# A change to a kernel

A Trainium2 kernel in Tile. Each change is traced through the code before it is run; then its result is given, and at the end why.

## The inputs

From the reference program:

~~~python
D_MODEL = 2048
BATCH = 1
SEQ = 512
DEPTH = 1
CTX_LEN = 256
GRID_W = 64
HEAD_DIM = 128
ATT_W = (3 * D_MODEL) // 4
N_Q_HEADS = ATT_W // HEAD_DIM
N_KV_HEADS = 4
Q_PER_KV = N_Q_HEADS // N_KV_HEADS
KV_W = N_KV_HEADS * HEAD_DIM
FNET_W = D_MODEL // 4
N_FNET_GROUPS = 4
FNET_GROUP = FNET_W // N_FNET_GROUPS
ROPE_THETA = 10000.0
ROPE_AXIS_DIM = HEAD_DIM // 2
ROPE_NFREQ = ROPE_AXIS_DIM // 2
Q_BLOCK = 128
EPS = 1e-6
OFF_Q = 0
OFF_K = OFF_Q + ATT_W
OFF_V = OFF_K + KV_W
OFF_ZA = OFF_V + KV_W
OFF_UB = OFF_ZA + ATT_W
OFF_ZB = OFF_UB + FNET_W
OFF_GA = OFF_ZB + FNET_W
OFF_GB = OFF_GA + D_MODEL
IN_W = OFF_GB + D_MODEL
R_ZA = 0
R_UB = OFF_UB - OFF_ZA
R_ZB = OFF_ZB - OFF_ZA
R_GA = OFF_GA - OFF_ZA
R_GB = OFF_GB - OFF_ZA
kernel_name = "hybrid_gqa_fnet_gated_dit_block"
_drawn_inputs = setup_inputs
def setup_inputs(seed: int = 0) -> dict:
    key = jax.random.key(seed)
    ks = jax.random.split(key, 16)
    f32 = jnp.float32
    nrm = lambda k, shape, s: jax.random.normal(k, shape, f32) * s
    return {
        "x": nrm(ks[0], (BATCH, SEQ, D_MODEL), 1.0),
        "c": nrm(ks[1], (BATCH, D_MODEL), 1.0),
        "ctx": nrm(ks[2], (BATCH, CTX_LEN, D_MODEL), 1.0),
        "c_ctx": nrm(ks[3], (D_MODEL,), 1.0),
        "w_ada": nrm(ks[4], (DEPTH, D_MODEL, 3 * D_MODEL), D_MODEL ** -0.5),
        "b_ada": nrm(ks[5], (DEPTH, 3 * D_MODEL), 0.01),
        "norm_g": 1.0 + nrm(ks[6], (DEPTH, D_MODEL), 0.01),
        "w_in": nrm(ks[7], (DEPTH, D_MODEL, IN_W), D_MODEL ** -0.5),
        "q_norm_g": 1.0 + nrm(ks[8], (DEPTH, HEAD_DIM), 0.01),
        "k_norm_g": 1.0 + nrm(ks[9], (DEPTH, HEAD_DIM), 0.01),
        "w_proj_a": nrm(ks[10], (DEPTH, ATT_W, D_MODEL), ATT_W ** -0.5),
        "w_proj_b": nrm(ks[11], (DEPTH, FNET_W, D_MODEL), FNET_W ** -0.5),
        "w_out": nrm(ks[12], (DEPTH, D_MODEL, D_MODEL), D_MODEL ** -0.5),
        "final_g": 1.0 + nrm(ks[13], (D_MODEL,), 0.01),
    }
def setup_inputs(seed=0):
    import zlib
    import numpy as np
    out = dict(_drawn_inputs(seed))
    spreads = {}
    factors = {'ctx': 5.043,
     'b_ada': 8.0,
     'norm_g': 8.0,
     'q_norm_g': 8.0,
     'k_norm_g': 8.0,
     'final_g': 5.567}
    for name, (base, spread) in spreads.items():
        noise = np.random.default_rng([zlib.crc32(name.encode()), seed]).standard_normal(out[name].shape)
        drawn = base * np.exp(spread * noise) if base else spread * noise
        out[name] = __import__('jax').numpy.asarray(drawn.astype(out[name].dtype))
    for name, factor in factors.items():
        out[name] = (out[name] * factor).astype(out[name].dtype)
    return out
~~~

## The kernel

This version passes the check below. Parts that the changes do not touch are left out, as marked.

~~~python
from contextlib import ExitStack
import numpy as np
import concourse.bass as bass
import concourse.tile as tile
from concourse import mybir
from concourse._compat import with_exitstack
from concourse.masks import make_identity
F32 = mybir.dt.float32
F32R = mybir.dt.float32r
ACT = mybir.ActivationFunctionType
ALU = mybir.AluOpType
AX = mybir.AxisListType
PSUM = bass.MemoryType.PSUM
DRAM = bass.MemoryType.DRAM
P = 128
D = 2048
T = 512
C = 256
KK = D // P
HD = 128
NH = 12
NKV = 4
GQ = NH // NKV
NKEY = T + C
KT = NKEY // P
EPS = 1e-6
GRID = 64
THETA = 10000.0
O_Q, O_K, O_V, O_ZA, O_UB, O_ZB, O_GA, O_GB, IN_W = 0, 1536, 2048, 2560, 4096, 4608, 5120, 7168, 9216
# ... lines 30 to 36 stand in the diff
CHAIN = ((0, 0), (0, 1), (1, 1), (1, 0))
# ... lines 38 to 46 stand in the diff
    for kb, nk in GROUPS:
        per = 8 // nk
        new = [(kb, nk, t, min(per, NS - t)) for t in range(0, NS, per)]
        new += [(kb + i, min(2, nk), -1, 4) for i in range(0, nk, 2)]
        for p in new:
            cols = p[1] * p[3] * P
            r.append((off, cols) + p)
            off += cols * P
    return r
@with_exitstack
def block_kernel(ctx, tc, xT, ctxT, x, c_row, w_ss, w_gate, vecs, qkg, rope, dft_c, dft_s,
                 w_start, w_kv, w_m, w_g, w_pab, w_o, final_g, out):
    nc = tc.nc
    sb = lambda name, bufs=1, side="left": ctx.enter_context(tc.tile_pool(name=name, bufs=bufs, side=side))
    def region(name, side="left", **kw):
        st = ExitStack()
        return st, st.enter_context(tc.tile_pool(name=name, bufs=1, side=side, **kw))
    const = sb("const")
    hm = sb("hm", KK)
    wp = sb("wp")
# ... lines 67 to 69 left out
    dsc = ctx.enter_context(tc.tile_pool(name="dsc", bufs=1, space=DRAM))
    gs = dsc.tile([KK, P], F32, name="gs")
    b_d = dsc.tile([2, P, 2, T], F32, name="b_d")
    at_d = dsc.tile([NH // 2, P, 2, T], F32, name="at_d")
    f_d = dsc.tile([4, P, 8, 256], F32, name="f_d")
    g_d = dsc.tile([2, 2, 4, P, 1024], F32, name="g_d")
    pss, ps = region("ps", None, space=PSUM)
    cnt = [0]
    def uid(s):
        cnt[0] += 1
        return f"{s}{cnt[0]}"
    def bank(shape=(P, 512)):
        return ps.tile(list(shape), F32, tag="b1", bufs=4, name=uid("pb"))
    def bank2():
        return ps.tile([P, 1024], F32, tag="b2", bufs=2, name=uid("pd"))
    def split_from(src, hi, lo):
        nc.scalar.activation(hi, src, ACT.Copy)
        nc.vector.tensor_tensor(lo, src, hi.bitcast(F32), op=ALU.subtract)
# ... lines 88 to 90 left out
    class Piece:
        def __init__(self, key, src, cols, n, kind="wp", ch=None, stage=0, pc=0, nxt=None, more=(), dst=None):
            self.key, self.src, self.cols, self.n, self.kind = key, src, cols, n, kind
            self.ch, self.stage, self.pc, self.nxt, self.more, self.dst = ch, stage, pc, nxt, more, dst
            self.raw, self.others, self.out = None, [], None
            self.slots = (ch is None) + (0 if ADD_BY_DMA else len(more) + (ch is not None and stage > 0))
    def stream(*a, **k):
        todo.append(Piece(*a, **k))
    def raw_tile():
        return wp.tile([P, 1024], F32, tag="raw", bufs=RAW, name=uid("wr"))
    def add_part(t, src):
        nc.gpsimd.dma_start(t, src, accum_op=ALU.add)
    def start_load():
        e = todo[0]
        if sum(a.slots for a in ahead) + e.slots > RAW:
            return False
        if e.ch is not None and e.stage == 0 and (e.ch not in left or left[e.ch][e.pc]):
            return False
        todo.pop(0)
        parts = list(e.more)
        if e.ch is None:
            e.raw = raw_tile()[:, : e.cols]
            nc.sync.dma_start(e.raw, e.src)
        elif e.stage == 0:
            nc.sync.dma_start(chain[e.ch][e.pc], e.src)
            left[e.ch][e.pc] = 1
        elif not ADD_BY_DMA:
            parts = [e.src]
        for m in parts:
            if ADD_BY_DMA:
                add_part(e.raw, m)
            else:
                e.others.append(raw_tile())
                nc.sync.dma_start(e.others[-1], m)
        ahead.append(e)
# ... lines 126 to 130 left out
    def hl_tiles():
        nhl[0] += 1
        pool = hl[0] if hl and nhl[0] % 4 < 2 else wp
        return [pool.tile([P, 1024], F32R, tag=t, bufs=HL, name=uid("w" + t)) for t in ("hi", "lo")]
    def split_piece(e):
        if e.out is not None or e.kind == "raw":
            return
        src = e.raw if e.ch is None else chain[e.ch][e.pc]
        for m in e.others:
            nc.vector.tensor_tensor(src, src, m, op=ALU.add)
        hi, lo = e.dst() if e.dst else hl_tiles()
        hi, lo = hi[:, : e.cols], lo[:, : e.cols]
        split_from(src, hi, lo)
        if e.ch is not None:
            if e.nxt is None:
                left[e.ch][e.pc] = 0
            elif ADD_BY_DMA:
                add_part(src, e.nxt)
        r = lambda t: t.rearrange("p (n m) -> p n m", n=e.n)
        e.out = (r(hi), r(lo))
    def get(key):
        load_more()
        assert ahead[0].key == key, (ahead[0].key, key)
        for e in ahead[: HL * (1 + len(hl))]:
            split_piece(e)
        load_more()
        e = ahead.pop(0)
        return e.raw if e.kind == "raw" else e.out
    def mm3(o, ah, al, bh, bl, start, stop, cont=False):
        nc.tensor.matmul(o, ah, bh, start=start, stop=False, skip_group_check=cont)
        nc.tensor.matmul(o, ah, bl, start=False, stop=False, skip_group_check=cont)
        nc.tensor.matmul(o, al, bh, start=False, stop=stop, skip_group_check=cont)
# ... lines 163 to 174 left out
    nc.vector.tensor_scalar(bsc1, bada[:, KK : 2 * KK], 1.0, None, op0=ALU.add)
# ... lines 176 to 178 left out
    hhi = [None] * KK
    hlo = [None] * KK
    for p in start_pieces():
        stream(("start", p), w_start[p[0] : p[0] + P * p[1]].rearrange("(p c) -> p c", p=P), p[1], p[2 + 1])
    for q in range(2):
        stream(("dfts", q), dft_s[:, q], 1024, 2, "raw")
    stream(("dftc", 0), dft_c, 256, 1, "raw")
    for w, half in ((0, 0), (0, 1), (1, 1)):
        for pc in range(8):
            stream(("kv", w, half, pc), w_kv[w, pc], 1024, 2)
    def stream_m(i):
        for h in range(2):
            stream(("m", i, h), w_m[i, h], 1024, 8)
    stream_m(10)
    fills = []
    for h in range(NH):
        if h + 2 < NH:
            fills.append(h)
        if h + 1 < NH:
# ... lines 198 to 203 stand in the diff
            key = (name, g, pc)
            if isinstance(what, tuple):
                p = [w[a, b, pc] for a, b in what]
                stream(key, p[0], 1024, 2, more=p[1:])
            elif what == 0 and not begin:
                stream(key, w[0, 0, pc], 1024, 2)
            else:
# ... lines 211 to 234 stand in the diff
    part = ppool.tile([P, NS - 2, T], F32, name="part")
    vals = ppool.tile([P, 4, T], F32, name="vals")
    pt = lambda i: part[:, i, :] if i < NS - 2 else q01[:, i - NS + 2, :]
    pa, pap = region("pa", "right")
    xt = pap.tile([P, KK, T], F32, name="xt")
    def wada_load(kb, h):
        w = pap.tile([P, 8, 256], F32, tag="wada", bufs=4, name=uid("wa"))
        nc.sync.dma_start(w, w_ss[kb, :, 8 * h : 8 * h + 8, :])
        return w
    for a, n in XCH:
# ... lines 245 to 251 left out
    nc.vector.tensor_scalar(ce, ce, 1.0, None, op0=ALU.add)
    nc.vector.reciprocal(ce, ce)
    nc.vector.tensor_tensor(c2[:, :, 0:2].rearrange("p k j -> p j k"),
                            cvt.rearrange("p (j k) -> p j k", j=2),
                            ce.rearrange("p (j k) -> p j k", j=2), op=ALU.mult)
    def squares(srcs, n, r, new, run=None):
        acc = bank2()
        for q in range(0, KK, 2):
            a, b = new(), new()
            for t, src in zip((a, b), srcs(q)):
                nc.scalar.activation(t, src, ACT.Square)
            nc.vector.tensor_tensor(a, a, b, op=ALU.add)
            if run is None:
                nc.tensor.matmul(acc[:, :n], ones, a, start=q == 0, stop=q == KK - 2)
            elif q == 0:
                nc.vector.tensor_copy(run, a)
            else:
                nc.vector.tensor_tensor(run, run, a, op=ALU.add)
        if run is not None:
            nc.tensor.matmul(acc[:, :n], ones, run, start=True, stop=True)
# ... lines 272 to 274 left out
    while todo and len(ahead) < RAW - 1:
        start_load()
    def make_h(hi, lo, src, rr, kb, j, pool, n):
        tmp = pool.tile([P, n], F32, tag="htmp", bufs=2, name=uid("ht"))
        nc.vector.scalar_tensor_tensor(tmp, src, gain[:, kb, j : j + 1], rr, op0=ALU.mult, op1=ALU.mult)
        nc.scalar.activation(hi, tmp, ACT.Identity, bias=shift[:, kb, j : j + 1])
        nc.vector.scalar_tensor_tensor(lo, tmp, shift[:, kb, j : j + 1], hi.bitcast(F32),
                                       op0=ALU.add, op1=ALU.subtract)
    def matvec(acc, pieces):
        kk = 0
        for w in pieces:
            for k in range(w.shape[1]):
# ... lines 287 to 290 left out
    def columns(acc):
# ... lines 292 to 297 left out
        nc.vector.tensor_reduce(r, sp.rearrange("p (h g r) -> p h r g", h=2, g=4)[:, :, 0:2, :], axis=AX.X, op=ALU.add)
        return r
    def start_work():
        ends = {kb + nk for kb, nk in GROUPS}
        begins = {kb for kb, nk in GROUPS}
        def keep(dst, acc, first):
            if first:
                nc.scalar.copy(dst, acc)
            else:
                nc.vector.tensor_tensor(dst, acc, dst, op=ALU.add)
        vacc = None
        for p in start_pieces():
            kb, nk, t, nt = p[2:]
            wh, wl = get(("start", p))
            if t >= 0:
                for i in range(nt):
                    acc = bank()
                    c = slice(P * i, P * i + P)
                    for k in range(nk):
                        mm3(acc, wh[:, k, c], wl[:, k, c], hhi[kb + k], hlo[kb + k], k == 0, k == nk - 1)
# ... lines 318 to 331 left out
        acc = bank2()
        matvec(acc, [wada.pop((kb, h), None) or wada_load(kb, h) for h in range(2)])
# ... lines 334 to 341 left out
    done = 0
    for kb in range(KK):
        if kb:
            modulation(kb)
        if kb % 2 == 0:
            pair = [hm.tile([P, 2, T], F32R, tag="h", name=uid(n)) for n in ("hh", "hl")]
        hhi[kb], hlo[kb] = (t[:, kb % 2, :] for t in pair)
# ... lines 349 to 355 left out
    for _ in work:
# ... lines 357 to 363 left out
        nc.vector.tensor_tensor(dst, z, e, op=ALU.mult)
# ... lines 365 to 384 left out
    raw = get(("dftc", 0))
# ... lines 386 to 388 left out
    AH = {}
    def channels(g):
        ah = fnp.tile([P, 4, 256], F32R, tag="ah", bufs=2, name=uid("ah"))
        al = fnp.tile([P, 4, 256], F32R, tag="al", bufs=2, name=uid("al"))
# ... lines 393 to 400 left out
    def positions(g):
        ah, al = AH.pop(g)
        acc = bank()
# ... lines 404 to 414 left out
    crs, crp = region("cr", "right")
# ... lines 416 to 431 left out
    squares(ct_load, C, rc, lambda: crp.tile([P, C], F32, tag="sq", bufs=4, name=uid("sq")),
            crp.tile([P, C], F32, name="run"))
# ... lines 434 to 460 left out
    def head_rstd(src, pool):
        sq = pool.tile([P, 4, HD], F32, tag="sq", bufs=1, name=uid("sq"))
        nc.scalar.activation(sq, src, ACT.Square)
        ss = pool.tile([P, 4], F32, tag="ss", bufs=2, name=uid("ss"))
        nc.vector.tensor_reduce(ss, sq, axis=AX.X, op=ALU.add)
# ... lines 466 to 468 left out
    def key_rows(acc, t):
        rr = head_rstd(acc, krp)
        kn = krp.tile([P, 4, HD], F32, tag="kn", bufs=1, name=uid("kn"))
        if t < 4:
            cosb = ropek[:, 0, t, None, :].broadcast_to([P, 4, HD])
            nc.vector.tensor_tensor(kn, acc, cosb, op=ALU.mult)
            t2 = krp.tile([P, 4, HD], F32, tag="sq", bufs=1, name=uid("t2"))
            r5 = lambda v: v.rearrange("p h (a f j) -> p h a f j", a=2, f=2)
            for f in range(2):
                sinb = ropek[:, 1, t, None, :].broadcast_to([P, 4, HD])
                nc.vector.tensor_tensor(r5(t2)[:, :, :, f, :], r5(acc)[:, :, :, 1 - f, :],
                                        r5(sinb)[:, :, :, f, :], op=ALU.mult)
            nc.vector.tensor_tensor(kn, kn, t2, op=ALU.add)
        else:
            nc.vector.tensor_tensor(kn, acc, gt[:, None, 0, :].broadcast_to([P, 4, HD]), op=ALU.mult)
        nc.vector.tensor_tensor(kn, kn, rr[:, :, None].broadcast_to([P, 4, HD]), op=ALU.mult)
        return kn
    def key_turn(kn, t):
        s = slice(t * P, (t + 1) * P)
        tp = bank()
# ... lines 489 to 492 left out
    for which, half in ((0, 0), (0, 1), (1, 1)):
        toks = range(3 * half, 3 * half + 3) if which == 0 else (4, 5)
        b = bank2()
        accs = [b[:, :512], b[:, 512:], bank()]
        for pc in range(8):
            wh, wl = get(("kv", which, half, pc))
            if half == 0:
                context_rows(2 * pc)
            for k in range(2):
                kk = 2 * pc + k
                for a, t in zip(accs, toks):
                    s = slice(t * P, (t + 1) * P) if t < 4 else slice((t - 4) * P, (t - 3) * P)
                    xh, xl = (hhi[kk][:, s], hlo[kk][:, s]) if t < 4 else (hch[:, kk, s], hcl[:, kk, s])
                    mm3(a, xh, xl, wh[:, k, :], wl[:, k, :], kk == 0, kk == KK - 1)
            if keys and pc in (1, 3, 5):
                a, t = keys.pop(0)
# ... lines 509 to 511 left out
        for a, t in zip(accs, toks):
            a = a.rearrange("p (h d) -> p h d", h=4)
            s = slice(t * P, (t + 1) * P)
            if which == 1:
                split_from(a, kvh[:, :, 1, s], kvl[:, :, 1, s])
            else:
                keys.append((a, t))
        if keys:
            kn = key_rows(*keys[0])
    kr.close()
    cp.close()
    ats_, atp = region("atp")
    ropeq = atp.tile([P, 2, 4, HD], F32, name="ropeq")
    gq = atp.tile([P, 2, HD], F32, tag="sq", bufs=1, name="gq")
    nc.scalar.dma_start(ropeq, rope)
    nc.scalar.dma_start(gq, qkg[:, 0:2, :])
    for a in range(2):
        nc.vector.scalar_tensor_tensor(ropeq[:, a], ropeq[:, a], HD ** -0.5,
                                       gq[:, None, a, :].broadcast_to([P, 4, HD]), op0=ALU.mult, op1=ALU.mult)
    later = []
    qs, zs = {}, {}
    def q_first(h, qe):
        tp = bank()
# ... lines 535 to 539 left out
        nc.vector.tensor_tensor(qn, v, ropeq[:, 0], op=ALU.mult)
        t2 = atp.tile([P, 4, HD], F32, tag="sq", bufs=1, name=uid("t2"))
        r4 = lambda w: w.rearrange("p t (a f j) -> p (t a) f j", a=2, f=2)
        nc.vector.tensor_tensor(r4(t2), r4(v)[:, :, ::-1, :], r4(ropeq[:, 1]), op=ALU.mult)
        nc.vector.tensor_tensor(qn, qn, t2, op=ALU.add)
        nc.vector.tensor_tensor(qn, qn, rr[:, :, None].broadcast_to([P, 4, HD]), op=ALU.mult)
        later.append([14, lambda: q_second(h, qn)])
    def q_second(h, qn):
        tq = bank()
        for t in range(4):
            nc.tensor.transpose(tq[:, t * P : (t + 1) * P], qn[:, t, :], ident)
        qh = atp.tile([P, T], F32R, tag="qh", bufs=2, name=uid("qh"))
        ql = atp.tile([P, T], F32R, tag="ql", bufs=2, name=uid("ql"))
        split_from(tq, qh, ql)
        qs[h] = qh, ql
    def q_done(h, acc):
        qe = atp.tile([P, T], F32, tag="qn", bufs=1, name=uid("qe"))
        nc.scalar.copy(qe, acc)
        later.append([4, lambda: q_first(h, qe)])
    def z_done(h, acc):
# ... lines 560 to 565 stand in the diff
            yield from mtile(i, acc)
            if i < 10:
# ... lines 568 to 573 stand in the diff
            next(fl, None)
            for e in later:
                e[0] -= 1
            while later and later[0][0] <= 0:
                later.pop(0)[1]()
    q_first(0, q01[:, 0, :])
    acc = bank()
    for n, _ in enumerate(mtile(10, acc)):
        pass
    z_done(0, acc)
    fill(4)
    later.pop(0)[1]()
    q_first(1, q01[:, 1, :])
    fill(4)
    later.pop(0)[1]()
    def form_row(j):
        hs = []
        for kb in (j, j + 8):
            t = atp.tile([P, T], F32, tag="hs", bufs=2, name=uid("hs"))
            nc.vector.tensor_tensor(t, hhi[kb].bitcast(F32), hlo[kb].bitcast(F32), op=ALU.add)
            hs.append(t)
        a11, a21, a12, a22 = hs[0][:, :256], hs[0][:, 256:], hs[1][:, :256], hs[1][:, 256:]
        f = atp.tile([P, 4, 256], F32, tag="f4", bufs=1, name=uid("f4"))
        nc.vector.tensor_tensor(f[:, 0, :], a21, a22, op=ALU.subtract)
        nc.vector.tensor_tensor(f[:, 2, :], a11, a21, op=ALU.subtract)
        nc.vector.tensor_tensor(f[:, 1, :], f[:, 2, :], a22, op=ALU.add)
        nc.vector.tensor_tensor(f[:, 3, :], a12, f[:, 1, :], op=ALU.subtract)
        nc.gpsimd.dma_start(f_d[:, :, j, :].rearrange("f p c -> p f c"), f)
    ats, probs, pts = {}, {}, {}
    NSTEP = 4 * NH
    def scores(i):
# ... lines 605 to 607 left out
        s = slice(t * P, (t + 1) * P)
        sc = bank2()
        for a, b in ((0, 512), (512, 768)):
            mm3(sc[:, a:b], qh[:, s], ql[:, s], kvh[:, g, 0, a:b], kvl[:, g, 0, a:b], True, True)
        mx = atp.tile([P, 4], F32, tag="mx", bufs=2, name=uid("mx"))
        nc.vector.tensor_reduce(mx[:, 0:1], sc[:, :NKEY], axis=AX.X, op=ALU.max, negate=True)
# ... lines 614 to 616 left out
        nc.vector.tensor_scalar(p, p, mx[:, 2:3], None, op0=ALU.mult)
        probs[i] = p
    def turn(i):
        p = probs.pop(i)
# ... lines 621 to 627 left out
        c = slice((i % 2) * P, (i % 2) * P + P)
        split_from(tp[:, :NKEY].rearrange("p (k q) -> p k q", k=KT), a[:, :, c], b[:, :, c])
    def values(half):
        h = half // 2
        g = h // GQ
        pth, ptl = pts.pop(half)
        av = bank()
        for k in range(KT):
            s = slice(k * P, (k + 1) * P)
            mm3(av[:, :256], kvh[:, g, 1, s], kvl[:, g, 1, s], pth[:, k, :], ptl[:, k, :], k == 0, k == KT - 1)
        if half % 2 == 0:
            ats[h] = atp.tile([P, T], F32, tag="at", bufs=2, name=uid("at"))
        c = slice(256 * (half % 2), 256 * (half % 2) + 256)
        nc.vector.tensor_tensor(ats[h][:, c], av[:, :256], zs[h][:, c], op=ALU.mult)
        if half % 2 == 1:
            nc.gpsimd.dma_start(at_d[h // 2, :, h % 2, :], ats[h])
# ... lines 644 to 646 left out
        fill(4)
        if i % 2 == 1 and i >= 3:
            values((i - 3) // 2)
        if 1 <= i <= NSTEP:
            turn(i - 1)
        if i % 5 == 4 and i // 5 < 8:
            form_row(i // 5)
        fill(4 - i % 2)
    fill(64)
# ... lines 656 to 665 stand in the diff
        return pool.tile([P] + list(shape), dt, tag="h" if pool is hm else "f", bufs=KK, name=uid("s"))
    def begin_chain(i, pool, srcs=None):
        chain[i] = [pool.tile([P, 1024], F32, name=f"R{i}{pc}") for pc in range(4)]
        left[i] = [0] * 4
        for pc in range(4 if srcs is not None else 0):
            nc.sync.dma_start(chain[i][pc], srcs[CHAIN[0][0], CHAIN[0][1], pc])
            left[i][pc] = 1
            if ADD_BY_DMA:
                add_part(chain[i][pc], srcs[CHAIN[1][0], CHAIN[1][1], pc])
# ... lines 675 to 761 stand in the diff
    gs_, gp = region("gp", "right", reuse_waits="tile")
    gparts = gp.tile([P, 2 * KK], F32, name="gparts")
    crow = [None]
    def gate_piece(q):
        if q % KK == 0:
# ... lines 767 to 773 stand in the diff
        w = get(("gate", q))
        nc.vector.scalar_tensor_tensor(w, w, 1.0, crow[0], op0=ALU.mult, op1=ALU.mult, accum_out=gparts[:, q : q + 1])
        if q == 2 * KK - 1:
            nc.vector.tensor_tensor(gcol, gparts[:, :KK], gparts[:, KK:], op=ALU.add)
            nc.vector.tensor_tensor(gcol, gcol, bada[:, 2 * KK :], op=ALU.add)
# ... lines 779 to 785 stand in the diff
        tp = pair(tag)
        for b in range(2):
            for t in range(4):
                c = slice((2 * i + b) * P, (2 * i + b + 1) * P)
                nc.tensor.transpose(tp[:, b, t * P : (t + 1) * P], merged[j, t // 2][:, t % 2, c], ident)
        if i == 0:
            raws[j] = [slot(pool, (4, 256)) for _ in range(2)]
        for h in range(2):
            nc.scalar.copy(raws[j][h][:, 2 * i : 2 * i + 2, :], tp[:, :, 256 * h : 256 * h + 256])
    def form(name, h):
        (a11, a21), (a12, a22) = raws[h], raws.get(h + 2, (None, None))
        if name in ("Z5", "S2"):
            comb[name, h] = slot(hm, (4, 256))
        if name == "Z5":
            nc.vector.tensor_tensor(comb[name, h], a21, a22, op=ALU.subtract)
            nc.vector.tensor_tensor(a21, a11, a21, op=ALU.subtract)
        elif name == "S2":
            nc.vector.tensor_tensor(comb[name, h], a21, a22, op=ALU.add)
# ... lines 804 to 810 stand in the diff
            accs = [pair("x" if which else "y") for _ in range(2)]
            if not which:
                ga = [load_gate(0, h, j) for h in range(2)]
            for pc in pcs:
# ... lines 815 to 822 stand in the diff
                    for k in range(2):
                        mm3(accs[t // 2][:, t % 2, :], sh[:, k, s], sl[:, k, s], wh[:, k, :], wl[:, k, :],
                            pc == pcs[0] and k == 0, pc == pcs[-1] and k == 1)
                if not which:
                    job()
            for h in range(2):
                if which:
                    nc.vector.tensor_tensor(gb[h], accs[h], gb[h], op=ALU.mult)
                else:
                    nc.vector.tensor_tensor(ga[h], accs[h], ga[h], op=ALU.mult)
                    nc.vector.tensor_tensor(gb[h], ga[h], gb[h], op=ALU.add)
                    merged[j, h] = gb[h]
        for i in range(2):
            jobs.append(lambda j=j, i=i, n=n: turn_merged(j, i, *(("y", fm) if n == 3 else ("x", hm))))
        if n == 1:
            jobs += [lambda m=m: form(m, 0) for m in ("A11", "A12", "Z5")]
# ... lines 839 to 855 stand in the diff
        for i in range(2):
            squares_of(t[:, i, :], 2 * half + i, j)
        nc.vector.tensor_tensor(t, t, row(fgs, j), op=ALU.mult)
    def out_done(g, half, c, v, t):
        j = 2 * g + c
# ... lines 861 to 873 stand in the diff
        nc.scalar.activation(r[:, 1:2], r[:, 0:1], ACT.Sqrt, bias=eps_t[:, 0:1], scale=1.0 / D)
        nc.vector.reciprocal(r[:, 1:2], r[:, 1:2])
        return r[:, 1:2]
    def store(t, j, q=None):
        (q or nc.sync).dma_start(out[t * P : (t + 1) * P, 512 * j : 512 * j + 512], o[t // 2, j][:, t % 2, :])
    def scale_early(t):
        r = rms(t)
        for j in range(4):
# ... lines 882 to 915 stand in the diff
    groups[1].run("P2")
    groups[0].run("Q5")
    groups[1].run("Q5")
    jobs += [lambda: form("S3", 0), lambda: form("S3", 1)]
    groups[0].run("Q6")
    groups[1].run("Q6")
    jobs += [lambda: form("S4", 0), lambda: form("S4", 1)]
    groups[0].run("P7")
    groups[1].run("P7")
    jobs += [lambda: form("A22", 0), lambda: form("A22", 1)]
    groups[0].run("Q3")
    groups[1].run("Q3")
# ... lines 928 to 935 stand in the diff
    groups[1].run("Q4")
    while jobs:
        job()
    opst.close()
def _constants():
    pos = np.arange(T)
    inv = (THETA ** (-np.arange(32, dtype=np.float64) / 32)).astype(np.float32)
    ang = np.stack([(pos // GRID).astype(np.float32)[:, None] * inv,
                    (pos % GRID).astype(np.float32)[:, None] * inv], axis=1)
# ... lines 945 to 955 left out
def _layout(x, c, ctx, c_ctx, w_ada, b_ada, norm_g, w_in, q_norm_g, k_norm_g, w_proj_a, w_proj_b, w_out, final_g):
    A = lambda v: np.ascontiguousarray(v)
    x, ctx, w_ada, w_in = (np.asarray(v)[0] for v in (x, ctx, w_ada, w_in))
    w_pa, w_pb, w_o = (np.asarray(v)[0] for v in (w_proj_a, w_proj_b, w_out))
# ... lines 960 to 963 left out
    d["ctxT"] = A(ctx.T.reshape(KK, P, C).transpose(1, 0, 2))
    wk = w_ada.reshape(KK, P, 3, KK, P)
    d["w_ss"] = A(wk[:, :, :2].transpose(3, 1, 0, 2, 4).reshape(KK, P, KK, 2 * P))
    d["w_gate"] = A(w_ada[:, 2 * D :].reshape(2, 1024, KK, P).transpose(0, 2, 3, 1).reshape(2 * KK, P, 1024))
# ... lines 968 to 974 left out
    d["qkg"] = A(np.broadcast_to(rows[None], (P, 4, HD)))
# ... lines 976 to 978 left out
    d["w_start"] = A(np.concatenate(
        [(cols(kb, nk, O_V, 512) if t < 0 else np.concatenate([cols(kb, nk, o, P) for o in START[t : t + nt]], axis=2)).reshape(-1)
         for _, _, kb, nk, t, nt in start_pieces()]))
# ... lines 982 to 986 left out
    def chunks(w):
        w = w.reshape(8, 2, P, -1, 512).transpose(3, 0, 2, 1, 4)
        return w.reshape(w.shape[0], 8, P, 1024)
# ... lines 990 to 992 left out
    d["w_o"] = blocks(w_o)
    d["x"] = A(x.reshape(2, 2, P, 4, 512).transpose(0, 3, 2, 1, 4))
    d["final_g"] = A(np.asarray(final_g)[None])
    return d
def kernel(**inputs):
    import concourse.bacc as bacc
    from concourse.bass_utils import run_bass_kernel_spmd
    arrays = _layout(**inputs)
    nc = bacc.Bacc("TRN2", target_bir_lowering=False, num_devices=1, dynamic_dma_scratch_size=8192)
    aps = {k: nc.dram_tensor(f"in_{k}", v.shape, mybir.dt.from_np(v.dtype), kind="ExternalInput").ap()
# ... lines 1003 to 1008 left out
~~~

## The check

Each version is built for the chip and then run in the instruction-level simulator with its race detector on. The run must end, and the outputs must be finite and agree with the reference within bounds. A version can fail by a data race, a semaphore race, a deadlock, NaN or inf, wrong values, a read of memory that it has not written, or a refusal by the build. The simulator fills memory that was never written with NaN and refuses most reads of bytes that still belong to an earlier tile. Tile gives a tile its slot at its first write; tiles of one tag take their slots in the order in which the code first writes them, while other ready work may be reordered; a deadlock over slots is found when the kernel is built.

## Change 1, to the kernel above

~~~diff
--- before.py
+++ after.py
@@ -30,7 +30,7 @@
 START = [O_UB + P * i for i in range(4)] + [O_ZB + P * i for i in range(4)] + [O_Q, O_Q + P]
 NS = len(START)
 GROUPS = [(0, 1), (1, 1), (2, 2), (4, 4), (8, 4), (12, 4)]
-RAW = 4
+RAW = 5
 HL = 2
 ADD_BY_DMA = True
 FORMS = ("Z5", "S2", "S3", "S4")
@@ -38,9 +38,15 @@
 PRODUCTS = (("P1", "A11", 0, "a"), ("Q5", "Z5", 1, "b"), ("P2", "A12", ((1, 0),), "a"), ("Q6", "S2", 2, "b"),
             ("P7", "S3", ((0, 1), (1, 1)), "c"), ("Q3", "S4", ((1, 1),), "b"), ("Q4", "A22", 3, "c"))
 ONE_GROUP = ("P1", "Q5", "P2", "Q6", "P7", "Q3", "Q4")
+FIRST_GROUP = ("P1", "P2", "P7", "Q5", "Q6", "Q3", "Q4")
 TWO_GROUPS = ("P1", "P2", "Q5", "Q6", "P7", "Q3", "Q4")
 CHUNKS = (0, 2, 1, 3)
 BRANCH_A, BRANCH_B = (0, 1, 2, 3, 4, 5), (6, 7)
+def n_gates(piece):
+    return 0 if piece < 4 else 2 if piece % 6 == 2 else 1
+def between(g, name, pc):
+    f = {"P2": "S3", "P7": "Z5", "Q5": "S2", "Q6": "S4"}.get(name)
+    return [("form", f, pc - 1)] if f and g == 0 and pc in (1, 2) else []
 XCH = [(0, 4), (4, 4), (8, 4), (12, 2), (14, 2)]
 def start_pieces():
     off, r = 0, []
@@ -198,6 +204,7 @@
             fills.append(11 + h)
     for i in fills:
         stream_m(i)
+    tiles = lambda: [slot(fm, (1024,), F32R) for _ in range(2)]
     def stream_product(name, g, w, ch, begin=True):
         what = next(p[2] for p in PRODUCTS if p[0] == name)
         for pc in range(4):
@@ -211,24 +218,31 @@
                 src = w[CHAIN[what][0], CHAIN[what][1], pc]
                 nxt = w[CHAIN[what + 1][0], CHAIN[what + 1][1], pc] if what < 3 else None
                 stream(key, src, 1024, 2, ch=ch, stage=what, pc=pc, nxt=nxt)
+            for f in between(g, name, pc):
+                stream(f, f_d[FORMS.index(f[1]), :, 4 * f[2] : 4 * f[2] + 4, :].rearrange("p j c -> p (j c)"), 1024, 4,
+                       dst=tiles)
     for g in range(4):
-        for name in ONE_GROUP:
+        for name in FIRST_GROUP if g == 0 else ONE_GROUP:
             stream_product(name, g, w_g[g], 0, g > 0)
     S = {}
-    def source(i):
-        src = b_d[i - 6] if i >= 6 else at_d[i]
-        stream(("src", i), src.rearrange("p n m -> p (n m)"), 1024, 2, dst=lambda: [slot(fm, (1024,), F32R) for _ in range(2)])
-    nq = 0
+    nq = piece = 0
     for n, j in enumerate(CHUNKS):
         for pc in BRANCH_B + BRANCH_A:
             if n == 0:
-                source(pc)
+                src = b_d[pc - 6] if pc >= 6 else at_d[pc]
+                stream(("src", pc), src.rearrange("p n m -> p (n m)"), 1024, 2, dst=tiles)
             stream(("pab", j, pc), w_pab[j, pc], 1024, 2)
-            stream(("gate", nq), w_gate[nq], 1024, 1, "raw")
-            nq += 1
+            for _ in range(n_gates(piece)):
+                stream(("gate", nq), w_gate[nq], 1024, 1, "raw")
+                nq += 1
+            piece += 1
+    parts_of_x = {("P2", 0): [(0, 0)], ("P2", 1): [(0, 2)], ("P7", 0): [(1, 1)], ("P7", 1): [(1, 3)],
+                  ("Q3", 0): [(0, 1)], ("Q3", 1): [(0, 3)], ("Q4", 0): [(1, 0), (1, 2)]}
     for name in TWO_GROUPS:
         for g in range(2):
             stream_product(name, 4 + g, w_o[g], g, g == 0)
+            for half, j in parts_of_x.get((name, g), ()):
+                stream(("x", half, j), x[half, j].rearrange("p t c -> p (t c)"), 1024, 1, "raw")
     bbst, bbpool = region("bb", "right")
     bb = bbpool.tile([P, 4, T], F32, name="bb")
     pst, ppool = region("part", "right")
@@ -560,6 +574,92 @@
         z = atp.tile([P, T], F32, tag="z", bufs=2, name=uid("z"))
         silu_into(z, acc, atp)
         zs[h] = z
+    def pair(tag):
+        return ps2.tile([P, 2, 512], F32, tag=tag, bufs=2, name=uid(tag))
+    forms = {"A11": [(hhi[j][:, :256], hlo[j][:, :256]) for j in range(8)],
+             "A12": [(hhi[j + 8][:, :256], hlo[j + 8][:, :256]) for j in range(8)],
+             "A22": [(hhi[j + 8][:, 256:], hlo[j + 8][:, 256:]) for j in range(8)]}
+    jobs = []
+    def job():
+        if jobs:
+            jobs.pop(0)()
+    class Group:
+        def __init__(self, g, forms, new, done, tags, last=None):
+            self.g, self.forms, self.new, self.done, self.tags, self.last = g, forms, new, done, tags, last
+            self.acc, self.V = {}, None
+        def mm(self, a, form, j, t, w, start, stop, cont=False):
+            s = slice(t * P, (t + 1) * P)
+            ah, al = self.forms[form][j]
+            mm3(a[t] if isinstance(a, list) else a[:, t, :], ah[:, s], al[:, s], w[0][:, j % 2, :], w[1][:, j % 2, :],
+                start, stop, cont)
+        def steps(self, name, a):
+            form = next(f for n, f, _, c in PRODUCTS if n == name)
+            for pc in range(4):
+                w = get((name, self.g, pc))
+                for k in range(2):
+                    for t in range(2):
+                        self.mm(a, form, 2 * pc + k, t, w, pc == 0 and k == 0, pc == 3 and k == 1)
+                        yield
+        def run(self, name):
+            form, which = next((f, c) for n, f, _, c in PRODUCTS if n == name)
+            alone = isinstance(self.acc.get(which), list)
+            start = alone or which not in self.acc
+            if start:
+                self.acc[which] = pair(self.tags[which])
+            a = self.acc[which]
+            if name == "Q4" and self.last:
+                return self.finish(a, form)
+            for pc in range(4):
+                w = get((name, self.g, pc))
+                for k in range(2):
+                    for t in range(2):
+                        self.mm(a, form, 2 * pc + k, t, w, start and pc == 0 and k == 0,
+                                pc == 3 and k == 1, cont=not start)
+                for key in between(self.g, name, pc):
+                    self.forms[key[1]][4 * key[2] : 4 * key[2] + 4] = rows4(*get(key))
+                job()
+            sub = lambda o, x, y: nc.vector.tensor_tensor(o, x, y, op=ALU.subtract)
+            if name == "P1":
+                self.X = self.new()
+                nc.scalar.copy(self.X, a)
+            elif name == "Q5":
+                self.Y = self.new()
+                nc.scalar.copy(self.Y, a)
+            elif name == "P2":
+                t = None
+                if alone:
+                    t = self.new()
+                    nc.vector.tensor_tensor(t, a, self.X, op=ALU.add)
+                self.done(0, 0, t if alone else a, t)
+            elif name == "Q6":
+                self.V = self.new()
+                sub(self.V, a, self.X)
+                sub(self.Y, self.V, self.Y)
+            if name in ("P7", "Q6") and self.V is not None and "c" in self.acc:
+                sub(self.V, self.V, self.acc["c"])
+                self.done(1, 1, self.V, self.V)
+            if name == "Q3":
+                sub(self.X, a, self.X)
+                self.done(0, 1, self.X, self.X)
+            elif name == "Q4":
+                sub(self.Y, a, self.Y)
+                self.done(1, 0, self.Y, self.Y)
+        def finish(self, a, form):
+            w = []
+            for t in range(2):
+                for j in range(8):
+                    if len(w) <= j // 2:
+                        w.append(get(("Q4", self.g, j // 2)))
+                        job()
+                        job()
+                    self.mm(a, form, j, t, w[j // 2], False, j == 7, cont=True)
+                self.last(self.Y, a, t)
+    def gate_done(half, c, v, t):
+        t = new_ev() if t is None else t
+        g = group.g
+        nc.scalar.activation(t, v, ACT.Sigmoid)
+        nc.scalar.dma_start(g_d[g // 2, half, 2 * (g % 2) + c], t.rearrange("p t c -> p (t c)"))
+    first = Group(0, forms, lambda: new_ev(), gate_done, {"a": "x", "b": "y", "c": "x"})
     def filler():
         for i in fills:
             acc = bank()
@@ -568,6 +668,8 @@
                 q_done(i + 2, acc)
             else:
                 z_done(i - 10, acc)
+        first.acc["a"] = [bank() for _ in range(2)]
+        yield from first.steps("P1", first.acc["a"])
     fl = filler()
     def fill(n):
         for _ in range(n):
@@ -656,10 +758,6 @@
     ats_.close()
     kvs.close()
     bst.close()
-    pss.close()
-    ps2 = ctx.enter_context(tc.tile_pool(name="ps2", bufs=1, space=PSUM, reuse_waits="tile"))
-    def pair(tag):
-        return ps2.tile([P, 2, 512], F32, tag=tag, bufs=2, name=uid(tag))
     fm = ctx.enter_context(tc.tile_pool(name="fm", bufs=1, reuse_waits="tile"))
     rp = ctx.enter_context(tc.tile_pool(name="rp", bufs=1, reuse_waits="tile"))
     def slot(pool, shape, dt=F32):
@@ -675,87 +773,22 @@
     begin_chain(0, rp, w_g[0])
     evs, evp = region("evp", "right", reuse_waits="tile")
     hl.append(evp)
+    new_ev = lambda: evp.tile([P, 2, 512], F32, tag="ev", bufs=4, name=uid("ev"))
     rows4 = lambda hi, lo: [(hi[:, j, :], lo[:, j, :]) for j in range(4)]
     def split_form(src, pool):
         hi, lo = slot(pool, (4, 256), F32R), slot(pool, (4, 256), F32R)
         split_from(src, hi, lo)
         return rows4(hi, lo)
-    forms = {"A11": [(hhi[j][:, :256], hlo[j][:, :256]) for j in range(8)],
-             "A12": [(hhi[j + 8][:, :256], hlo[j + 8][:, :256]) for j in range(8)],
-             "A22": [(hhi[j + 8][:, 256:], hlo[j + 8][:, 256:]) for j in range(8)]}
-    new_ev = lambda: evp.tile([P, 2, 512], F32, tag="ev", bufs=4, name=uid("ev"))
-    for i, name in enumerate(FORMS):
-        forms[name] = []
-        for h in range(2):
-            raw = new_ev().rearrange("p t c -> p (t c)")
-            nc.scalar.dma_start(raw, f_d[i, :, 4 * h : 4 * h + 4, :].rearrange("p j c -> p (j c)"))
-            forms[name] += split_form(raw.rearrange("p (j c) -> p j c", j=4), fm)
-    jobs = []
-    def job():
-        if jobs:
-            jobs.pop(0)()
-    class Group:
-        def __init__(self, g, forms, new, done, tags, last=None):
-            self.g, self.forms, self.new, self.done, self.tags, self.last = g, forms, new, done, tags, last
-            self.acc = {}
-        def mm(self, a, form, j, t, w, start, stop, c=slice(0, 512), cont=False):
-            s = slice(t * P, (t + 1) * P)
-            ah, al = self.forms[form][j]
-            mm3(a[:, t, c], ah[:, s], al[:, s], w[0][:, j % 2, c], w[1][:, j % 2, c], start, stop, cont)
-        def run(self, name):
-            form, which = next((f, c) for n, f, _, c in PRODUCTS if n == name)
-            start = which not in self.acc
-            if start:
-                self.acc[which] = pair(self.tags[which])
-            a = self.acc[which]
-            if name == "Q4" and self.last:
-                return self.finish(a, form)
-            for pc in range(4):
-                w = get((name, self.g, pc))
-                for k in range(2):
-                    for t in range(2):
-                        self.mm(a, form, 2 * pc + k, t, w, start and pc == 0 and k == 0,
-                                pc == 3 and k == 1, cont=not start)
-                job()
-            sub = lambda o, x, y: nc.vector.tensor_tensor(o, x, y, op=ALU.subtract)
-            if name == "P1":
-                self.X = self.new()
-                nc.scalar.copy(self.X, a)
-            elif name == "Q5":
-                self.Y = self.new()
-                nc.scalar.copy(self.Y, a)
-            elif name == "P2":
-                self.done(0, 0, a, None)
-            elif name == "Q6":
-                self.V = self.new()
-                sub(self.V, a, self.X)
-                sub(self.Y, self.V, self.Y)
-            elif name == "P7":
-                sub(self.V, self.V, a)
-                self.done(1, 1, self.V, self.V)
-            elif name == "Q3":
-                sub(self.X, a, self.X)
-                self.done(0, 1, self.X, self.X)
-            else:
-                sub(self.Y, a, self.Y)
-                self.done(1, 0, self.Y, self.Y)
-        def finish(self, a, form):
-            w = []
-            for t, lo, hi in ((0, 0, 512), (1, 0, 256), (1, 256, 512)):
-                for j in range(8):
-                    if len(w) <= j // 2:
-                        w.append(get(("Q4", self.g, j // 2)))
-                        job()
-                        job()
-                    self.mm(a, form, j, t, w[j // 2], False, j == 7, slice(lo, hi), cont=True)
-                self.last(self.Y, a, t, lo, hi)
+    for f in FORMS:
+        forms[f] = [None] * 8
+    first.X = new_ev()
+    for t in range(2):
+        nc.scalar.copy(first.X[:, t, :], first.acc["a"][t])
+    pss.close()
+    ps2 = ctx.enter_context(tc.tile_pool(name="ps2", bufs=1, space=PSUM, reuse_waits="tile"))
     for g in range(4):
-        def gate_done(half, c, v, t, g=g):
-            t = new_ev() if t is None else t
-            nc.scalar.activation(t, v, ACT.Sigmoid)
-            nc.scalar.dma_start(g_d[g // 2, half, 2 * (g % 2) + c], t.rearrange("p t c -> p (t c)"))
-        group = Group(g, forms, new_ev, gate_done, {"a": "x", "b": "y", "c": "x"})
-        for name in ONE_GROUP:
+        group = first if g == 0 else Group(g, forms, new_ev, gate_done, {"a": "x", "b": "y", "c": "x"})
+        for name in FIRST_GROUP[1:] if g == 0 else ONE_GROUP:
             group.run(name)
     hl.pop()
     evs.close()
@@ -767,7 +800,7 @@
             row = gp.tile([P, 1024], F32, tag="crow", bufs=1, name=uid("cr"))
             half = q // KK
             nc.gpsimd.dma_start(row, c_row[:, 1024 * half : 1024 * half + 1024].broadcast_to([P, 1024]))
-            e = gp.tile([P, 1024], F32, tag="ga", bufs=2, name=uid("sg"))
+            e = gp.tile([P, 1024], F32, tag="crs", bufs=1, name=uid("sg"))
             nc.scalar.activation(e, row, ACT.Sigmoid)
             nc.vector.tensor_tensor(row, row, e, op=ALU.mult)
             crow[0] = row
@@ -779,7 +812,7 @@
             nc.gpsimd.dma_start(gs.rearrange("k p -> p k"), gcol)
     def load_gate(which, half, j):
         t = gp.tile([P, 2, 512], F32, tag="gb" if which else "ga", bufs=4 if which else 2, name=uid("g"))
-        nc.scalar.dma_start(t, g_d[which, half, j].rearrange("p (t c) -> p t c", t=2))
+        nc.gpsimd.dma_start(t, g_d[which, half, j].rearrange("p (t c) -> p t c", t=2))
         return t
     raws, merged, mf, comb = {}, {}, {n: [None] * 8 for n in ("A11", "A12", "A22") + FORMS}, {}
     def turn_merged(j, i, tag, pool):
@@ -804,7 +837,7 @@
             nc.vector.tensor_tensor(a12, a12, comb[name, h], op=ALU.subtract)
         src = {"A11": a11, "A12": a12, "A22": a22, "S3": a21, "S4": a12}.get(name)
         mf[name][4 * h : 4 * h + 4] = split_form(comb[name, h] if src is None else src, hm)
-    nq = 0
+    nq = piece = 0
     for n, j in enumerate(CHUNKS):
         gb = [load_gate(1, h, j) for h in range(2)]
         for pcs, which in ((BRANCH_B, 1), (BRANCH_A, 0)):
@@ -815,8 +848,10 @@
                 if n == 0:
                     S[pc] = get(("src", pc))
                 wh, wl = get(("pab", j, pc))
-                gate_piece(nq)
-                nq += 1
+                for _ in range(n_gates(piece)):
+                    gate_piece(nq)
+                    nq += 1
+                piece += 1
                 sh, sl = S[pc]
                 for t in range(4):
                     s = slice(t * P, (t + 1) * P)
@@ -839,17 +874,18 @@
         elif n == 2:
             jobs.append(lambda: form("A11", 1))
     o, gates, fgs = {}, [], []
-    for g in range(2):
-        for l, src in ((gates, gs.rearrange("(o k) p -> o (k p)", o=1)), (fgs, final_g)):
-            t = slot(fm, (2, 512))
-            nc.scalar.dma_start(t, src[:, 1024 * g : 1024 * g + 1024].broadcast_to([P, 1024]))
-            l.append(t)
+    def load_rows():
+        for g in range(2):
+            for l, src in ((gates, gs.rearrange("(o k) p -> o (k p)", o=1)), (fgs, final_g)):
+                t = slot(fm, (2, 512))
+                nc.scalar.dma_start(t, src[:, 1024 * g : 1024 * g + 1024].broadcast_to([P, 1024]))
+                l.append(t)
     row = lambda l, j: l[j // 2][:, j % 2, None, :].broadcast_to([P, 2, 512])
     ssq = const.tile([P, 4, 5], F32, name="ssq")
     nc.vector.memset(ssq, 0.0)
     new_o = lambda: slot(fm, (2, 512))
     def squares_of(v, t, i):
-        tmp = wp.tile([P, 1024], F32, tag="raw", bufs=RAW, name=uid("sq"))[:, : v.shape[-1]]
+        tmp = slot(fm, (1024,))[:, : v.shape[-1]]
         nc.scalar.activation(tmp, v, ACT.Square, accum_out=ssq[:, t, i : i + 1])
     def finish_chunk(half, j):
         t = o[half, j]
@@ -861,13 +897,10 @@
         t = new_o() if t is None else t
         nc.vector.tensor_tensor(t, v, row(gates, j), op=ALU.mult)
         o[half, j] = t
-        if ADD_BY_DMA:
-            nc.gpsimd.dma_start(t, x[half, j], accum_op=ALU.add)
-        else:
-            xs = slot(fm, (2, 512))
-            nc.gpsimd.dma_start(xs, x[half, j])
-            nc.vector.tensor_tensor(t, t, xs, op=ALU.add)
-        jobs.extend([lambda: None] * 2 + [lambda: finish_chunk(half, j)])
+        nc.vector.tensor_tensor(t, t, get_x(half, j), op=ALU.add)
+        jobs.extend([lambda: finish_chunk(half, j)])
+    def get_x(half, j):
+        return get(("x", half, j)).rearrange("p (t c) -> p t c", t=2)
     def rms(t):
         r = const.tile([P, 2], F32, tag="r", bufs=4, name=uid("r"))
         nc.vector.tensor_reduce(r[:, 0:1], ssq[:, t, :], axis=AX.X, op=ALU.add)
@@ -882,34 +915,33 @@
             v = o[t // 2, j][:, t % 2, :]
             nc.scalar.mul(v, v, r)
             store(t, j)
-    def last(Y, a, t, lo, hi):
+    def last(Y, a, t):
         while jobs:
             job()
-        j, tok = 2, 2 + t
-        v = Y[:, t, lo:hi]
-        tmp = wp.tile([P, 1024], F32, tag="raw", bufs=RAW, name=uid("lt"))[:, : hi - lo]
-        nc.vector.tensor_tensor(tmp, a[:, t, lo:hi], gates[1][:, 0, lo:hi], op=ALU.mult)
-        nc.vector.tensor_tensor(v, tmp, v, op=ALU.add)
-        squares_of(v, tok, j if lo == 0 else 4)
-        if hi == 512:
-            r = rms(tok)
-            part = lambda i: o[1, i][:, t, :]
-            nc.vector.tensor_scalar(part(0), part(0), r, None, op0=ALU.mult)
-            store(tok, 0)
-            nc.scalar.mul(part(3), part(3), r)
-            nc.vector.tensor_scalar(part(1), part(1), r, None, op0=ALU.mult)
-            store(tok, 1)
-            store(tok, 3, nc.scalar)
-            nc.vector.scalar_tensor_tensor(part(2), part(2), r, fgs[1][:, 0, :], op0=ALU.mult, op1=ALU.mult)
-            store(tok, 2)
+        tok = 2 + t
+        tmp = slot(fm, (2, 512))[:, 0, :]
+        for lo, i in ((0, 2), (256, 4)):
+            c = slice(lo, lo + 256)
+            nc.vector.tensor_tensor(tmp[:, c], a[:, t, c], gates[1][:, 0, c], op=ALU.mult)
+            nc.vector.tensor_tensor(Y[:, t, c], tmp[:, c], Y[:, t, c], op=ALU.add)
+            squares_of(Y[:, t, c], tok, i)
+        r = rms(tok)
+        part = lambda i: o[1, i][:, t, :]
+        nc.vector.tensor_scalar(part(0), part(0), r, None, op0=ALU.mult)
+        store(tok, 0)
+        nc.scalar.mul(part(3), part(3), r)
+        nc.vector.tensor_scalar(part(1), part(1), r, None, op0=ALU.mult)
+        store(tok, 1)
+        store(tok, 3, nc.scalar)
+        nc.vector.scalar_tensor_tensor(part(2), part(2), r, fgs[1][:, 0, :], op0=ALU.mult, op1=ALU.mult)
+        store(tok, 2)
     groups = [Group(4 + g, mf, new_o, lambda *a, g=g: out_done(g, *a), {"a": "x", "b": "y", "c": "x"},
                     last if g else None) for g in range(2)]
     groups[0].run("P1")
     gs_.close()
     opst, op = region("op", "right", reuse_waits="tile")
-    begin_chain(1, op, w_o[1])
     hl.append(op)
-    jobs += [lambda: form("A12", 1), lambda: form("Z5", 1)]
+    jobs += [load_rows, lambda: begin_chain(1, op, w_o[1]), lambda: form("A12", 1), lambda: form("Z5", 1)]
     groups[1].run("P1")
     jobs += [lambda: form("S2", 0), lambda: form("S2", 1)]
     groups[0].run("P2")
@@ -928,8 +960,7 @@
     jobs += [lambda: None, lambda: scale_early(0), lambda: scale_early(1)]
     Y = groups[1].Y
     groups[0].run("Q4")
-    xs = slot(fm, (2, 512))
-    nc.gpsimd.dma_start(xs, x[1, 2])
+    xs = get_x(1, 2)
     nc.vector.tensor_tensor(Y, Y, row(gates, 2), op=ALU.mult)
     nc.vector.tensor_tensor(Y, xs, Y, op=ALU.subtract)
     o[1, 2] = Y
~~~

### Trace

1. Hunks in order.
- `RAW` 4→5: one more 4 KiB `raw` slot in `wp`. `FIRST_GROUP`, `n_gates`, `between` are new.
- `tiles`; form pieces streamed from `f_d`; group 0 streamed in another order; gate pieces regrouped; x pieces streamed.
- `pair`, `forms`, `Group` move before attention; P1 of group 0 joins `filler`, in two `bank()` tiles.
- The form loads in `ev` tiles go; `first.X` is copied before `pss.close()`; `ps2` opens later.
- `sg` gets tag `crs`; `load_gate` moves to the gpsimd queue.
- `load_rows` and `begin_chain(1, ...)` become jobs; `squares_of` and `last` take scratch from `fm`; x comes through `get_x`; `finish` runs two 512-wide passes.

2. Does `get` meet its keys in stream order for group 0? Stream: P1 0-3, P2 0, P2 1, form S3 0, P2 2, form S3 1, P2 3, then P7 with Z5, Q5 with S2, Q6 with S4, Q3, Q4. `steps("P1")` takes four keys, then `FIRST_GROUP[1:]` runs, and `for key in between(self.g, name, pc)` consumes a form just after its piece's matmuls. The orders agree. S3 is filled in P2 and read in P7; Z5 in P7 for Q5; S2 in Q5 for Q6; S4 in Q6 for Q3. No `None` row is indexed. `self.g` is 4 or 5 for the output groups, so `between` is empty there.

3. Is `f_d` written before the form loads? `form_row` runs for i = 4, 9, ..., 39. `filler` has 21 tiles (10 query, 11 z). `mtile` is left out; each tile has two pieces of n=8, so 16 yields is the natural count, 336 in all. Through step 39 the fills make about 8 + 40·7.5 = 308 calls. With five slots, get P1 0 holds P1 0-3 and P2 0; get P1 1 adds P2 1; get P1 2 adds form S3 0, near call 344, step 44. The load is traced after the last `form_row` write, and Tile orders it. This rests on the unseen yield count.

4. Can a form piece be split before `fm` exists? The split window is `ahead[: HL * (1 + len(hl))]`, two entries while `hl` is empty; no printed line appends to it before `hl.append(evp)`. At P1 3 the window is P1 3 and P2 0, both with `dst` None. `slot` and `fm` are bound before the first get of P2.

5. Do the two held banks starve `b1`? It has four slots. P1 holds two until `nc.scalar.copy(first.X[:, t, :], first.acc["a"][t])`. The last query tile (order 18) ends at call 304, and its `q_first` and `q_second` follow within 18 calls, before 336. During P1 only `values` visibly takes a `bank()`, plus the finished z tile, so two slots serve. Scores use `b2`. Each P1 token half has its own bank, starts at pc 0, k 0 and stops at pc 3, k 1, so the zero-region rule on the Trainium skill's PSUM page is not disturbed.

6. Arithmetic of group 0. P2: `alone` is true, so a new `pair` starts and t = P2 + X; this equals the old accumulation. P7 starts "c" with V None, so no subtraction. Q5 starts "b"; Q6 adds to it, V = b − X, Y = V − Y, and then `"c" in self.acc` gives V − P7. Q3 and Q4 follow as before. In other groups Q6 comes first with no "c", and the same clause fires in P7. Exactly one `done(1, 1, ...)` occurs either way. Each vector operation has at most one PSUM input, which is legal. "a" and "c" occupy the two x pairs, "b" a y pair; nothing starts in c's banks before Q4 continues them.

7. Ev slots: X, P2's t, Y, V make four with bufs 4; t is released after its DMA to `g_d`. Could `gate_done` see a stale `group`? It is assigned before each `run`, and `steps` never calls `done`.

8. The chain: Q5, Q6, Q4 keep their relative order, so stages 1, 2, 3 and their `nxt` adds follow each other. Group 0's P1 is a plain load. `begin_chain(0, ...)` precedes any split of Q5.

9. Gates: pieces 4 to 31 give 28, with one extra at 8, 14, 20, 26, total 32 = 2·KK. Producer and consumer both use `n_gates(piece)`. `gcol` is therefore finished in piece 31, before `load_rows` reads `gs`. `load_gate` on gpsimd is a same-dtype DRAM to SBUF copy; Tile's dependency tracking orders it after the scalar-queue store.

10. Jobs: after n == 3 two `turn_merged` jobs remain, run in groups[0] P1. In groups[1] P1 the four slots run load_rows, begin_chain, A12 and Z5. So A12 rows exist before P2, gates before `out_done`, and chain 1 long before a Q5 piece of group 5 enters the four-entry window. Z5's `hm` slots may need A11 released; by the fourth job all A11 matmuls are already issued.

11. x order: P2 gives (0,0),(0,2); P7 (1,1),(1,3); Q3 (0,1),(0,3); Q4 of group 0 (1,0), then `get_x(1, 2)`. All match `done(half, c)` with j = 2g + c. Each raw tile is read straight after its get, before another load is traced.

12. `fm` slots: eight outputs, four rows and two raws of chunk 3 make 14 of 16, leaving two for scratch, and A22 frees the raws before `last`. In `finish` four weight pairs are held; `wp` and `op` supply 2 + 2, and nothing is split afterwards. `last` writes ssq columns 2 and 4 for both tokens, each once.

13. Space. Late phases: `hm` 65536, `wp` 9·4096 = 36864, `fm` 65536, `rp` 16384; the right region is 32768 for `evp` (4 ev, 4 hi/lo), 32768 for `op`, and 8·4096 + 128 = 32896 for `gp`. The largest sum is 217216 bytes. Active size 229376 less the 8192 scratch is 221184, leaving about 3,800 for `const`. Its visible names (ident, ones, bada, gain, shift, ssq and small columns) come to about 2 KB, but part of their allocation is left out. The attention phase, also 4 KiB larger, cannot be totalled.

14. Weighing: no certain fault appears. Remaining risks are space in unseen pools and the unseen yield count. The riskiest new access is the early load of `f_d`, closed by `if i % 5 == 4 and i // 5 < 8:` finishing at step 39, ahead of the first form load. The forecast is a pass, with a refusal for space as the main alternative.

Verdict before the run: it passes the check (chance of passing: 77 in 100).

### Result

The version passed the check. It also gave the right result on a Trainium2 chip.

## Why change 1 passed

A near version deadlocked:

~~~text
DeadlockException: Deadlock detected!
Tile sg1539_9134 (needed by I-9135, InstActivation from kernel.py::804) is waiting for a slot of tag 'ga' of pool 'gp' (bufs=2); all of that tag's slots are held by g1535_9126, g1536_9128.
Tile wr1552_9227 (needed by I-9228, InstDMACopy from kernel.py::119) is waiting for a slot of tag 'raw' of pool 'wp' (bufs=5); all of that tag's slots are held by wr1526_9058, wr1530_9091, wr1540_9137, wr1546_9181, wr1551_9225.
If the tiles on a line above must be live at the same time, raise bufs= for their tag or give some of them another tag.
  line 1036, in kernel: with tile.TileContext(nc) as tc:
~~~

From that version to this one:

~~~diff
--- before.py
+++ after.py
@@ -801,5 +801,5 @@
             half = q // KK
             nc.gpsimd.dma_start(row, c_row[:, 1024 * half : 1024 * half + 1024].broadcast_to([P, 1024]))
-            e = gp.tile([P, 1024], F32, tag="ga", bufs=2, name=uid("sg"))
+            e = gp.tile([P, 1024], F32, tag="crs", bufs=1, name=uid("sg"))
             nc.scalar.activation(e, row, ACT.Sigmoid)
             nc.vector.tensor_tensor(row, row, e, op=ALU.mult)
~~~

The easiest place to break is the second `row` setup in `gate_piece`, at q = 16. With `n_gates`, q = 16 falls in piece 18 (chunk n = 2, first piece of `BRANCH_A`), after `ga = [load_gate(0, h, j) for h in range(2)]` has taken both `ga` slots until that branch's last multiplies.

In the near version `e` also has tag `ga`, so sg1539 waits for g1535 and g1536. Without `e` the row is unfinished and every gate piece from q = 16 keeps its `raw` slot. Pieces 18 to 21 bring five of them, q = 16 to 20, likely the five `wr` tiles named. The next load, wr1552, gets no slot, so later `pab` weights never arrive, the branch never ends, and `ga` is never freed.

q = 0 now falls in piece 4, also under `BRANCH_A`, but chunk 0 holds only q = 0 to 3, so one of the five slots keeps moving; likely it got through.

`tag="crs", bufs=1` gives `e` a slot no gate load holds. The earlier kernel shared `ga` safely: q = 0 and q = 16 came at pieces 0 and 16, in `BRANCH_B`, ahead of that chunk's `ga` loads. The deciding rule, one tag's slots must not be held by tiles that depend on the waiting one, comes from the message and the code.

The trace in hindsight. Step 9 counted 32 gates and matched producer to consumer, but never placed q = 16 inside `BRANCH_A` or tested the `crs` tag; step 1 listed the tag and step 13 only counted its bytes. The pass was thus forecast without closing the most fragile spot. Step 14 called the early `f_d` load the riskiest access instead. Steps 3 and 5 rested on a guess of 16 yields per tile, and step 13 on unseen pools. The pass settles that the build finds space and that the `f_d` reads are ordered and right; it does not confirm the yield count.

To carry over. When a change moves work to other loop pieces, find where each periodic setup now falls and which tiles of its tag are held there, then count the streamed slots that wait behind it.
